# A change to a kernel

A Trainium2 kernel in Tile for eight cores. Each change is traced through the code before it is run; then its result is given, and at the end why.

## The inputs

From the reference program:

~~~python
D_MODEL = 1024
BATCH = 1
SEQ = 1024
DEPTH = 1
GRID_W = 64
CTX_LEN = 256
D_HYENA = D_MODEL // 2
SHORT_CONV = 3
FILTER_BANDS = 16
FILTER_EMB = 1 + 2 * FILTER_BANDS
FILTER_ORDER = 64
DECAY_TARGET = 1e-2
FAST_DECAY_PCT = 0.3
SLOW_DECAY_PCT = 1.5
HEAD_DIM = 64
D_ATTN = D_MODEL // 2
N_HEADS = D_ATTN // HEAD_DIM
N_KV_HEADS = N_HEADS // 4
GQA_GROUP = N_HEADS // N_KV_HEADS
D_KV = N_KV_HEADS * HEAD_DIM
WINDOW = 128
BLOCK = 128
NB_SIDE = WINDOW // BLOCK
KEYS_PER_BLOCK = (2 * NB_SIDE + 1) * BLOCK
ROPE_BASE = 10000.0
NEG_INF = -1e30
N_BRANCHES = 2
IN_SPLITS = (3 * D_HYENA, 3 * D_HYENA + D_ATTN, 3 * D_HYENA + D_ATTN + D_KV, 3 * D_HYENA + D_ATTN + 2 * D_KV)
IN_COLS = IN_SPLITS[-1] + N_BRANCHES * D_MODEL
N_GROUPS = 4
EXPERTS_PER_GROUP = 4
N_EXPERTS = N_GROUPS * EXPERTS_PER_GROUP
TOP_K = 2
D_EXPERT = D_MODEL // 4
LN_EPS = 1e-5
DEEPNORM_ALPHA = (2.0 * DEPTH) ** 0.25
DEEPNORM_BETA = (8.0 * DEPTH) ** -0.25
~~~

The reference program's inputs, by name, type and shape, before any split over the cores:

~~~text
x: bfloat16 [1, 1024, 1024]
c: bfloat16 [1, 1024]
ctx: bfloat16 [1, 256, 1024]
c_ctx: bfloat16 [1024]
ada_w: bfloat16 [1, 1024, 6144]
ada_b: bfloat16 [1, 6144]
w_in: bfloat16 [1, 1024, 4352]
hy_conv_w: bfloat16 [1, 3, 1, 1536]
hy_conv_b: bfloat16 [1, 1536]
hy_w1: bfloat16 [1, 33, 64]
hy_b1: bfloat16 [1, 64]
hy_w2: bfloat16 [1, 64, 64]
hy_b2: bfloat16 [1, 64]
hy_w3: bfloat16 [1, 64, 64]
hy_b3: bfloat16 [1, 64]
hy_w4: bfloat16 [1, 64, 1024]
hy_freq: bfloat16 [1, 64]
hy_bias: bfloat16 [1, 512]
attn_sinks: bfloat16 [1, 8]
w_branch_hy: bfloat16 [1, 512, 1024]
w_branch_attn: bfloat16 [1, 512, 1024]
w_out: bfloat16 [1, 1024, 1024]
ln1_g: bfloat16 [1, 1024]
ln1_b: bfloat16 [1, 1024]
w_group: bfloat16 [1, 1024, 4]
b_group: bfloat16 [1, 4]
w_router: bfloat16 [1, 1024, 16]
b_router: bfloat16 [1, 16]
w_gate_e: bfloat16 [1, 16, 1024, 256]
w_up_e: bfloat16 [1, 16, 1024, 256]
w_down_e: bfloat16 [1, 16, 256, 1024]
ln2_g: bfloat16 [1, 1024]
ln2_b: bfloat16 [1, 1024]
~~~

## The kernel

This version passes the check below. Parts that the changes do not touch are left out, as marked.

~~~python
import math
import ml_dtypes
import numpy as np
import concourse.bass as bass
from concourse import mybir
F32 = mybir.dt.float32
BF = mybir.dt.bfloat16
ACT = mybir.ActivationFunctionType
ALU = mybir.AluOpType
AX = mybir.AxisListType
GROUPS = [list(range(8))]
ALPHA = 2.0 ** 0.25
EPS = 1e-5
L = 1024
NEG = -1e30
def _tables():
    bf = ml_dtypes.bfloat16
    t = {}
    i = np.arange(L, dtype=np.float64)
    ang = np.pi * np.outer(2 * i + 1, 2 * i + 1) / 4096.0
    t["ctab"] = np.cos(ang).astype(bf)
    phi = np.pi * (i + 0.5) / 2048.0
# ... lines 23 to 38 left out
    col = np.tile(np.arange(64), 16)
    ra = np.concatenate([row[:, None] * inv, col[:, None] * inv], -1)
    ra = np.tile(np.repeat(ra.T, 2, axis=0), (2, 1))
# ... lines 42 to 61 left out
    return t
def input_shard_spec():
    a = ("core_a", "core_b", "hbm")
    return {
        "x": (None, a, None),
        "ctx": (None, a, None),
        "w_gate_e": (None, a, None, None),
        "w_up_e": (None, a, None, None),
        "w_down_e": (None, a, None, None),
    }
def kernel(tc, ins, outs):
# ... lines 73 to 75 left out
    V, S, G, PE, SY = nc.vector, nc.scalar, nc.gpsimd, nc.tensor, nc.sync
    def gather(out, in_, stream, pattern="R p f -> S p R f", **kw):
        with tc.collective(replica_groups=GROUPS, shared_outs=[out], sems=1, stream=stream) as cc:
            inc = cc.remote_dma_broadcast_einops(out, in_, remote_sem=cc.sems[0], **(kw or {"repeat": pattern}))
            cc.wait_inc(cc.sems[0], inc, acquire=[out])
    with tc.sbuf_pool(name="cpool", bufs=1) as cp, tc.sbuf_pool(name="work", bufs=2) as wp, \
            tc.psum_pool(name="ps", bufs=4) as pp, tc.tile_pool(name="dr", bufs=1, space=bass.MemoryType.DRAM) as dp:
        def sb(shape, dt=BF, name=None, tag=None):
            return cp.tile(shape, dt, name=name, tag=tag or name)
        def bank(dt=F32):
            return pp.tile([128, 512 if dt == F32 else 1024], dt, name="bank", tag="bank")
        adaw = ins["ada_w"][0].rearrange("(p k) n -> p k n", k=8)
        xs = sb([128, 1024], BF, "xs")
        S.dma_start(out=xs[:], in_=ins["x"][0])
        cs = sb([32, 1024], BF, "cs", "s2")
        S.dma_start(out=cs[:], in_=ins["ctx"][0])
        cin = sb([128, 8, 2], BF, "cin")
        SY.dma_start(out=cin[:, :, 0], in_=ins["c"][0].rearrange("(p k) -> p k", k=8))
        SY.dma_start(out=cin[:, :, 1], in_=ins["c_ctx"][:].rearrange("(p k) -> p k", k=8))
        adaA = sb([128, 8, 256], BF, "adaA", "q4")
        SY.dma_start(out=adaA[:], in_=adaw[:, :, bass.ds(pid * 256, 256)])
        adab = sb([1, 768], BF, "adab")
        SY.dma_start(out=adab[:, 0:256], in_=ins["ada_b"][:, bass.ds(pid * 256, 256)])
        cst = sb([128, 5, 128], BF, "cst")
        S.dma_start(out=cst[:], in_=tab["cst"][:])
        ident = cst[:, 0, :]
# ... lines 102 to 105 left out
        SY.dma_start(out=w1b[:], in_=ins["hy_w1"][0])
        zt = sb([97, 512], F32, "zt", "s3")
        SY.dma_start(out=zt[:], in_=tab["zt"][:])
# ... lines 109 to 112 left out
        SY.dma_start(out=w4[0:64], in_=ins["hy_w4"][0].rearrange("k (j c) -> k j c", j=2)[:, :, bass.ds(pid * 64, 64)])
# ... lines 114 to 121 left out
        for dst, off in cols[0:2]:
            SY.dma_start(out=dst, in_=win[:, :, bass.ds(off, 64)])
        def warm(n):
            pw = bank()
            for _ in range(n):
                PE.matmul(pw[:], ident, cst[:, 1:5, :].rearrange("p a b -> p (a b)"), start=True, stop=True)
# ... lines 128 to 142 left out
        def stats(srcs, n=128):
            st = wp.tile([128, 2, 6], F32, name="bnst", tag="bnst")
            for j in range(2):
                V.bn_stats(out=st[0:n, j, :], in_=srcs[j])
            mv = wp.tile([128, 2], F32, name="bnmv", tag="bnmv")
            V.bn_aggr(out=mv[0:n], in_=st[0:n])
            rs = wp.tile([128, 1], F32, name="bnrs", tag="bnrs")
            V.tensor_scalar(out=rs[0:n], in0=mv[0:n, 1:2], scalar1=EPS, scalar2=None, op0=ALU.add)
            G.tensor_tensor(out=rs[0:n], in0=rs[0:n], in1=mhalf[0:n], op=ALU.pow)
            return mv, rs
        def halves(t, n=128):
            return [t[0:n, 0:512], t[0:n, 512:1024]]
        with tc.manual_schedule(engines={mybir.EngineType.PE, mybir.EngineType.DVE, mybir.EngineType.Activation, mybir.EngineType.SP}):
# ... lines 156 to 184 left out
            wG = sb([128, 8, 2, 128], BF, "wG")
# ... lines 186 to 234 left out
            def layer(l, src):
                ps = bank()
                PE.matmul(ps[:], w1f[:] if l == 0 else w2f[:, l - 1, :], src[:], start=True, stop=True)
                a = wp.tile([128, 512], F32, name="fa", tag="w2a")
                V.tensor_scalar(out=a[:], in0=ps[:], scalar1=frq[:], scalar2=fbb[:, l:l + 1], op0=ALU.mult, op1=ALU.add)
                rr = wp.tile([128, 512], F32, name="fr", tag="w2b")
                V.tensor_scalar(out=rr[:], in0=a[:], scalar1=12582912.0, scalar2=12582912.0, op0=ALU.add, op1=ALU.subtract)
                V.tensor_tensor(out=a[:], in0=a[:], in1=rr[:], op=ALU.subtract)
                hdn = wp.tile([128, 512], F32 if l < 2 else BF, name="hdn", tag="hdn")
                S.activation(hdn[:], a[:], ACT.Sin, scale=2 * math.pi)
                return hdn
# ... lines 246 to 253 left out
            evk = [evs[k // 4][:].rearrange("p r (k t) -> p r k t", k=4)[:, :, k % 4, :] for k in range(8)]
            def modulated(k):
                o, i_, s1, s2 = hT[:, k, :].rearrange("p (r t) -> p r t", r=8), evk[k][:, :, 0:128], mod[:, 8 + k, 0:1], mod[:, k, 0:1]
                if k % 4 == 3:
                    S.activation(o, i_, ACT.Identity, bias=s2, scale=s1)
                else:
                    V.tensor_scalar(out=o, in0=i_, scalar1=s1, scalar2=s2, op0=ALU.mult, op1=ALU.add)
# ... lines 261 to 265 left out
            for k in range(8):
                G.tensor_scalar(out=hcT[:, k, :].rearrange("p (r t) -> p r t", r=8), in0=evk[k][:, :, 128:160],
                                scalar1=mod[:, 8 + k, 1:2], scalar2=mod[:, k, 1:2], op0=ALU.mult, op1=ALU.add)
            def proj(w):
                ps = [bank(), bank()]
                for k in range(8):
                    for n in range(2):
                        PE.matmul(ps[n][:], w[:, k, :], hT[:, k, 512 * n:512 * n + 512], start=(k == 0), stop=(k == 7))
                return ps
            def conv(dst, up, c, n):
                t = wp.tile([128, 1024], BF, name="cv", tag="w2b")
                V.tensor_scalar(out=t[0:n], in0=up[0:n, 1:1025], scalar1=c[0:n, 1:2], scalar2=c[0:n, 3:4], op0=ALU.mult, op1=ALU.add)
                V.scalar_tensor_tensor(out=t[0:n], in0=up[0:n, 0:1024], scalar=c[0:n, 0:1], in1=t[0:n], op0=ALU.mult, op1=ALU.add)
                V.scalar_tensor_tensor(out=dst, in0=up[0:n, 2:1026], scalar=c[0:n, 2:3], in1=t[0:n], op0=ALU.mult, op1=ALU.add)
# ... lines 280 to 348 left out
            def rope_(n):
                s_ = slice(512 * n, 512 * n + 512)
                psw = bank()
                PE.matmul(psw[:], cst[:, 1, :], qk[:, s_], start=True, stop=True)
                ta = wp.tile([128, 512], BF, name="ta", tag="xa", bufs=1)
                tb = wp.tile([128, 512], BF, name="tb", tag="xb", bufs=1)
                V.tensor_tensor(out=ta[:], in0=qk[:, s_], in1=rope[:, 0, s_], op=ALU.mult)
                V.tensor_tensor(out=tb[:], in0=psw[:], in1=rope[:, 1, s_], op=ALU.mult)
                V.tensor_tensor(out=rot[:, s_], in0=ta[:], in1=tb[:], op=ALU.add)
                V.tensor_copy(kk[:, s_], rot[64:128, s_])
            tho = sb([128, 8, 256], BF, "tho", "m8a")
            open_ = {}
            def gates(t, u):
                if u == 0:
                    open_[t] = bank()
                pg = open_[t]
                for k in range(8):
                    PE.matmul(pg[:, 256 * u:256 * u + 256], hT[:, k, 128 * (t + u):128 * (t + u) + 128],
                              wG[:, k].rearrange("p j c -> p (j c)"), start=(k == 0), stop=(k == 7))
                if u == 1:
                    S.activation(tho[:, t:t + 2, :], pg[:].rearrange("p (u c) -> p u c", u=2), ACT.Tanh, scale=0.5)
# ... lines 370 to 401 left out
            modd = dp.tile([1, 4096], F32, name="modd")
# ... lines 403 to 411 left out
            def dft(h):
                fp = pp.tile([128, 4, 4, 64], F32, name="fp", tag="sp", bufs=2)
                for kc in range(4):
                    for t in range(8):
                        PE.matmul(fp[:, kc].rearrange("p a c -> p (a c)"), ctab[h][:, t, 128 * kc:128 * kc + 128],
                                  R4[:, t].rearrange("p a c -> p (a c)"), start=(t == 0), stop=(t == 7))
                return fp
            def spectrum(h, fp):
# ... lines 420 to 423 left out
                Hr = wp.tile(sh3, BF, name="Hr", tag="Hr")
                Hi = wp.tile(sh3, BF, name="Hi", tag="Hi")
                t1, t2, t3, t4 = (wp.tile(sh3, F32, name=f"t{i}", tag=f"t{i}", bufs=1) for i in range(4))
# ... lines 427 to 435 left out
                m = [wp.tile(sh3, BF, name=f"m{i}", tag=f"m{i}") for i in range(4)]
# ... lines 437 to 441 left out
                V.tensor_tensor(out=Yz[:, 4 * h:4 * h + 4], in0=m[2][:], in1=m[3][:], op=ALU.subtract)
            def inverse():
                py = [bank(), bank()]
                for kc in range(8):
                    for j, yy in enumerate((Yr, Yz)):
                        for n in range(2):
                            mv_ = ctab[n][:, kc, :] if j == 0 else ctab[1 - n][:, kc, ::-1]
                            PE.matmul(py[n][64 * n:64 * n + 64, :], yy[:, kc, :], mv_, start=(j == 0 and kc == 0), stop=(j == 1 and kc == 7))
                V.tensor_tensor(out=Yc[64:128, 0:4, :], in0=py[0][0:64, :].rearrange("p (a b) -> p a b", b=128),
                                in1=x0l[:].rearrange("p (a b) -> p a b", b=128), op=ALU.mult)
                V.tensor_tensor(out=Yc[64:128, 4:8, :], in0=py[1][64:128, :].rearrange("p (a b) -> p a b", b=128),
                                in1=vx0[64:128, 512:1024].rearrange("p (a b) -> p a b", b=128), op=ALU.mult)
            st = {}
            def blocks(n):
                return [n] + ([n - 1] if n > 0 else []) + ([n + 1] if n < 7 else [])
            def smm(n):
                q = rot[0:64, 128 * n:128 * n + 128]
                sp = pp.tile([128, 1024], F32, name="sp", tag="sp", bufs=2)
                PE.matmul(sp[:, 0:256], q, kc_[:], start=True, stop=True)
                for i, bl in enumerate(blocks(n)):
                    o = 256 + 128 * i
                    PE.matmul(sp[:, o:o + 128], q, kk[:, 128 * bl:128 * bl + 128], start=True, stop=(bl == n))
                    if bl != n:
                        PE.matmul(sp[:, o:o + 128], ident, cst[:, 2 if bl < n else 3, :], start=False, stop=True)
                st["s", n] = sp
            def smx(n):
                sp = st.pop(("s", n))
                nk = 256 + 128 * len(blocks(n))
                mx = wp.tile([128, 1], F32, name="mx", tag="mx")
                V.reduce_max(out=mx[:], in_=sp[:, 0:nk], axis=AX.X)
                nm = wp.tile([128, 1], F32, name="nm", tag="nm")
                V.tensor_scalar(out=nm[:], in0=mx[:], scalar1=-0.125, scalar2=nsink[:], op0=ALU.mult, op1=ALU.min)
                P = wp.tile([128, 640], BF, name="P", tag="P")
                sm = wp.tile([128, 2], F32, name="sm", tag="sm")
                S.activation(P[:, 0:nk], sp[:, 0:nk], ACT.Exp, bias=nm[:], scale=0.125, accum_out=sm[:, 0:1])
                S.activation(sm[:, 1:2], nm[:], ACT.Exp, bias=psink[:])
                st[n] = (P, sm, nk)
            def flip(n):
                P, sm, nk = st[n]
                den = wp.tile([128, 1], F32, name="den", tag="den")
                V.tensor_tensor(out=den[:], in0=sm[:, 0:1], in1=sm[:, 1:2], op=ALU.add)
                V.reciprocal(out=den[:], in_=den[:])
                Pn = wp.tile([128, 640], BF, name="Pn", tag="Pn")
                V.tensor_scalar(out=Pn[:, 0:nk], in0=P[:, 0:nk], scalar1=den[:], scalar2=None, op0=ALU.mult)
                ptp = bank(BF)
                for i in range(nk // 128):
                    PE.transpose(ptp[:, 128 * i:128 * i + 128], Pn[:, 128 * i:128 * i + 128], ident)
                PT = wp.tile([128, 640], BF, name="PT", tag="PT")
                S.copy(PT[:, 0:nk], ptp[:, 0:nk])
                st[n] = PT
            def values(n):
                PT = st.pop(n)
                if n % 4 == 0:
                    st["po"] = bank()
                po = st["po"]
                vals = [vc[:, 0, :], vc[:, 1, :]] + [va[:, bl, :] for bl in blocks(n)]
                for i, vv in enumerate(vals):
                    PE.matmul(po[0:64, 128 * (n % 4):128 * (n % 4) + 128], vv, PT[:, 128 * i:128 * i + 128], start=(i == 0), stop=(i == len(vals) - 1))
                if n % 4 == 3:
                    S.copy(Yc[0:64, n - 3:n + 1, :], po[0:64, :].rearrange("p (a b) -> p a b", b=128))
            f0 = dft(0)
            spectrum(0, f0)
# ... lines 504 to 513 left out
            inverse()
            wbo = sb([128, 2, 8, 1024], BF, "wbo_", "wbo")
            wb, wo = wbo[:, 0], wbo[:, 1]
            SY.dma_start(out=wb[64:128], in_=ins["w_branch_hy"][0].rearrange("(r c) n -> c r n", c=64))
            SY.dma_start(out=wb[0:64], in_=ins["w_branch_attn"][0].rearrange("(r c) n -> c r n", c=64))
            SY.dma_start(out=wo, in_=ins["w_out"][0].rearrange("(k p) n -> p k n", p=128))
            bcs = [sb([128, 2, 1024], F32, f"bc{h}", f"tc{h}") for h in range(2)]
            for h in range(2):
                SY.dma_start(out=bcs[h][:].rearrange("p a n -> p (a n)"), in_=modd[:, 2048 * h:2048 * h + 2048].to_broadcast([128, 2048]))
            g1b, sh2b, sc2b, g2b = bcs[0][:, 0, :], bcs[0][:, 1, :], bcs[1][:, 0, :], bcs[1][:, 1, :]
            g8 = sb([16, 128], BF, "g8")
            SY.dma_start(out=g8[0:8], in_=ins["ln1_g"][0].rearrange("(k p) -> k p", p=128))
            SY.dma_start(out=g8[8:16], in_=ins["ln1_b"][0].rearrange("(k p) -> k p", p=128))
            s8_ = sb([16, 128], F32, "s8_")
            SY.dma_start(out=s8_[:], in_=modd[0, 1024:3072].rearrange("(k p) -> k p", p=128))
            mg = sb([128, 1024], BF, "mg", "s11")
            mgT = sb([128, 8, 128], BF, "mgT", "s12")
            r4 = lambda ap: ap.rearrange("p (a b) -> p a b", b=128)
            we = sb([128, 2, 2, 8, 256], BF, "we", "ht")
            weg, weu = we[:, 0], we[:, 1]
            for e in range(2):
                SY.dma_start(out=weg[:, e], in_=ins["w_gate_e"][0, e].rearrange("(k p) f -> p k f", p=128))
                SY.dma_start(out=weu[:, e], in_=ins["w_up_e"][0, e].rearrange("(k p) f -> p k f", p=128))
            lnp = sb([128, 4, 1024], BF, "lnp", "m8a")
            for j, n in enumerate(["ln1_g", "ln1_b", "ln2_g", "ln2_b"]):
                SY.dma_start(out=lnp[:, j, :], in_=ins[n][:].to_broadcast([128, 1024]))
            g1h = sb([128, 1024], BF, "g1h", "s9")
            g2h = sb([128, 1024], BF, "g2h", "s8")
            fill = {0: (4, 1), 1: (6, 0), 2: (6, 1)}
            for n in range(8):
                if n < 6:
                    smm(n + 2)
                flip(n)
                if n < 6:
                    smx(n + 2)
                if n == 3:
                    S.activation(g1h[:], g1b, ACT.Copy, scale=0.5)
                    V.tensor_scalar(out=sc2b, in0=sc2b, scalar1=1.0, scalar2=None, op0=ALU.add)
                if n == 7:
                    S.copy(g2h[:], g2b)
                if n > 3:
                    V.tensor_tensor(out=wo[:, n - 4, :], in0=wo[:, n - 4, :], in1=g1h[:], op=ALU.mult)
                if n in fill:
                    gates(*fill[n])
                if n > 0:
                    values(n - 1)
            values(7)
        th = sb([128, 8, 2, 128], BF, "th", "big0")
        gather(th[:].rearrange("p r j c -> p r (j c)"), tho[:], "y", rearrange="R p S f -> S p R f")
        Ya = sb([128, 8, 128], BF, "Ya", "s13")
        gather(Ya[:], Yc[:], "x", rearrange="R p S f -> S p R f")
        with tc.manual_schedule(engines={mybir.EngineType.PE, mybir.EngineType.DVE}):
            lh = sb([128, 8, 3], F32, "lh")
            V.memset(lh[:, :, 2], 1.0)
            pgt = bank(BF)
            PE.transpose(pgt[:, 0:16], g8[:], cst[0:16, 0, 0:16])
            V.tensor_copy(lh[:, :, 0:2], pgt[:, 0:16].rearrange("p (a k) -> p k a", k=8))
            psc = bank()
            PE.transpose(psc[:, 0:16], s8_[:], idf[0:16, 0:16])
            sT = sb([128, 16], F32, "sT")
            V.tensor_copy(sT[:, 0:8], psc[:, 0:8])
            V.tensor_scalar(out=sT[:, 8:16], in0=psc[:, 8:16], scalar1=1.0, scalar2=None, op0=ALU.add)
            wm = sb([128, 8, 20], F32, "wm")
            V.tensor_tensor(out=wm[:], in0=wr[:], in1=sT[:, 8:16].unsqueeze(2).to_broadcast([128, 8, 20]), op=ALU.mult)
            wg = sb([128, 8, 20], F32, "wg")
            V.tensor_tensor(out=wg[:], in0=wm[:], in1=lh[:, :, 0:1].to_broadcast([128, 8, 20]), op=ALU.mult)
            prw = bank()
            for k in range(8):
                PE.matmul(prw[0:3, 0:20], lh[:, k, :], wm[:, k, :], start=(k == 0), stop=(k == 7))
            prs = bank()
            for k in range(8):
                PE.matmul(prs[0:1, 0:20], sT[:, k:k + 1], wr[:, k, :], start=(k == 0), stop=(k == 7))
            rows = sb([3, 20], F32, "rows")
            V.tensor_copy(rows[:], prw[0:3, 0:20])
            V.tensor_tensor(out=br[:], in0=br[:], in1=prs[0:1, 0:20], op=ALU.add)
            pco = bank()
            for j in range(3):
                PE.matmul(pco[:, 32 * j:32 * j + 20], idf[0:3, j:j + 1].to_broadcast([3, 128]), rows[:], start=True, stop=True)
            PE.matmul(pco[:, 96:116], onef[:], br[:], start=True, stop=True)
            rcc = sb([128, 4, 20], F32, "rcc")
            V.tensor_copy(rcc[:], pco[:, 0:128].rearrange("p (a b) -> p a b", b=32)[:, :, 0:20])
            for k in range(4, 8):
                V.tensor_tensor(out=wo[:, k, :], in0=wo[:, k, :], in1=g1h[:], op=ALU.mult)
            warm(6)
            br_ = []
            for n in range(2):
                s_ = slice(512 * n, 512 * n + 512)
                ph_, pa_ = bank(), bank()
                for r in range(8):
                    PE.matmul(ph_[:], Ya[64:128, r, :], wb[64:128, r, s_], start=(r == 0), stop=(r == 7))
                    PE.matmul(pa_[:], Ya[0:64, r, :], wb[0:64, r, s_], start=(r == 0), stop=(r == 7))
                br_.append((ph_, pa_))
            for n in range(2):
                s_ = slice(512 * n, 512 * n + 512)
                ph_, pa_ = br_[n]
                ma = wp.tile([128, 512], BF, name="ma", tag="xa", bufs=1)
                mb = wp.tile([128, 512], BF, name="mb", tag="xb", bufs=1)
                V.scalar_tensor_tensor(out=r4(ma[:]), in0=th[:, 4 * n:4 * n + 4, 0, :], scalar=1.0, in1=r4(ph_[:]), op0=ALU.add, op1=ALU.mult)
                V.scalar_tensor_tensor(out=r4(mb[:]), in0=th[:, 4 * n:4 * n + 4, 1, :], scalar=1.0, in1=r4(pa_[:]), op0=ALU.add, op1=ALU.mult)
                V.tensor_tensor(out=mg[:, s_], in0=ma[:], in1=mb[:], op=ALU.add)
            for n in range(2):
                for f in range(2):
                    V.tensor_tensor(out=wed[:, n, f, :], in0=wed[:, n, f, :], in1=g2h[:], op=ALU.mult)
            x1 = sb([128, 1024], F32, "x1", "x1")
            pxo = pp.tile([128, 2, 512], F32, name="pxo", tag="sp", bufs=2)
            for m in range(2):
                for j in range(2):
                    PE.matmul(pxo[:, m, :], cst2[:, 2 + j, :], xs[:, 512 * m:512 * m + 512], start=(j == 0), stop=False)
            for n in range(2):
                pmg = bank(BF)
                for k in range(4):
                    PE.transpose(pmg[:, 128 * k:128 * k + 128], mg[:, 512 * n + 128 * k:512 * n + 128 * k + 128], ident)
                S.copy(mgT[:, 4 * n:4 * n + 4, :], pmg[:, 0:512].rearrange("p (a b) -> p a b", b=128))
                if n == 0:
                    for k in range(4):
                        for m in range(2):
                            PE.matmul(pxo[:, m, :], mgT[:, k, :], wo[:, k, 512 * m:512 * m + 512], start=False, stop=False)
            for m in range(2):
                for k in range(4, 8):
                    PE.matmul(pxo[:, m, :], mgT[:, k, :], wo[:, k, 512 * m:512 * m + 512], start=False, stop=(k == 7))
        xp = sb([128, 1024], F32, "xp", "wG")
        x1T = sb([128, 8, 128], F32, "x1T", "q4")
        for n in range(2):
            S.copy(xp[:, 512 * n:512 * n + 512], pxo[:, n, :])
            pt2 = bank()
            for k in range(4):
                kk_ = 4 * n + k
                PE.transpose(pt2[:, 128 * k:128 * k + 128], xp[:, 128 * kk_:128 * kk_ + 128], idf[:])
            S.copy(x1T[:, 4 * n:4 * n + 4, :], pt2[:].rearrange("p (a b) -> p a b", b=128))
        pr = bank()
        for k in range(8):
            PE.matmul(pr[:, 0:20], x1T[:, k, :], wg[:, k, :], start=(k == 0), stop=(k == 7))
        done = []
        def norm_affine(dst, src_, mul, add):
            mv, rs = stats([src_[:, 0:512], src_[:, 512:1024]])
            done.extend([mv, rs])
            for n in range(2):
                s_ = slice(512 * n, 512 * n + 512)
                V.scalar_tensor_tensor(out=dst[:, s_], in0=src_[:, s_], scalar=mv[:, 0:1], in1=mul[:, s_], op0=ALU.subtract, op1=ALU.mult)
            for n in range(2):
                s_ = slice(512 * n, 512 * n + 512)
                V.scalar_tensor_tensor(out=dst[:, s_], in0=dst[:, s_], scalar=rs[:], in1=add[:, s_], op0=ALU.mult, op1=ALU.add)
        norm_affine(x1, pxo[:].rearrange("p a b -> p (a b)"), lnp[:, 0, :], lnp[:, 1, :])
        mv0, rs0 = done
        lt0 = sb([128, 20], F32, "lt0")
        V.scalar_tensor_tensor(out=lt0[:], in0=rcc[:, 0, :], scalar=mv0[:, 0:1], in1=pr[:, 0:20], op0=ALU.mult, op1=ALU.subtract)
        lt1 = sb([128, 20], F32, "lt1")
        V.scalar_tensor_tensor(out=lt1[:], in0=lt0[:], scalar=rs0[:], in1=rcc[:, 1, :], op0=ALU.mult, op1=ALU.subtract)
        mv, rs = stats(halves(x1))
        lt = sb([128, 20], F32, "lt")
        V.scalar_tensor_tensor(out=lt[:], in0=rcc[:, 2, :], scalar=mv[:, 0:1], in1=lt1[:], op0=ALU.mult, op1=ALU.add)
        nrs = sb([128, 1], F32, "nrs")
        V.tensor_scalar(out=nrs[:], in0=rs[:], scalar1=-1.0, scalar2=None, op0=ALU.mult)
        lg = sb([128, 20], F32, "lg")
        V.scalar_tensor_tensor(out=lg[:], in0=lt[:], scalar=nrs[:], in1=rcc[:, 3, :], op0=ALU.mult, op1=ALU.add)
        gm = sb([128, 1], F32, "gm")
        V.reduce_max(out=gm[:], in_=lg[:, 0:4], axis=AX.X)
        ohb = sb([128, 4], BF, "ohb")
        V.tensor_scalar(out=ohb[:], in0=lg[:, 0:4], scalar1=gm[:], scalar2=None, op0=ALU.is_ge)
        pps = bank()
        PE.matmul(pps[:, 0:4], cst2[:, 1, :], ohb[:], start=True, stop=True)
        PE.matmul(pps[0:1, 8:12], onesb[:, 0:1], ohb[:], start=True, stop=True)
        pmk = sb([128, 4], BF, "pmk")
        V.tensor_tensor(out=pmk[:], in0=pps[:, 0:4], in1=ohb[:], op=ALU.mult)
        perm = []
        for rd in range(2):
            pe_ = sb([128, 4, 64], BF, f"perm{rd}")
            V.tensor_tensor(out=pe_[:], in0=cst2[:, 0, 64 * rd:64 * rd + 64].unsqueeze(1).to_broadcast([128, 4, 64]),
                            in1=pmk[:].unsqueeze(2).to_broadcast([128, 4, 64]), op=ALU.is_equal)
            perm.append(pe_)
        h2 = sb([128, 1024], F32, "h2", "wG")
        h2b = sb([128, 1024], BF, "h2b", "s8")
        for n in range(2):
            s_ = slice(512 * n, 512 * n + 512)
            V.scalar_tensor_tensor(out=h2[:, s_], in0=x1[:, s_], scalar=mv[:, 0:1], in1=sc2b[:, s_], op0=ALU.subtract, op1=ALU.mult)
        for n in range(2):
            s_ = slice(512 * n, 512 * n + 512)
            V.scalar_tensor_tensor(out=h2b[:, s_], in0=h2[:, s_], scalar=rs[:], in1=sh2b[:, s_], op0=ALU.mult, op1=ALU.add)
        mo = sb([128, 7, 2048], BF, "mo", "wbo")
        rcv = [sb([128, 2, 8, 256], BF, f"rcv{rd}", f"big{rd}") for rd in range(2)]
        def spread(rd, h):
            sp = pp.tile([128, 4, 4, 64], F32, name="spm", tag="sp", bufs=2)
            for k in range(4):
                PE.matmul(sp[:, k].rearrange("p g w -> p (g w)"), h2b[:, 128 * (4 * h + k):128 * (4 * h + k) + 128],
                          perm[rd][:].rearrange("p g w -> p (g w)"), start=True, stop=True)
            snd = mo[:, 2 * rd + h, :].rearrange("p (g d k w) -> p g d k w", g=4, d=2, k=4)
            S.copy(snd[:, :, 0], sp[:].rearrange("p k g w -> p g k w"))
        def double(rd, h):
            snd = mo[:, 2 * rd + h, :].rearrange("p (g d f) -> p g d f", g=4, d=2)
            V.tensor_copy(snd[:, :, 1], snd[:, :, 0])
            gather(rcv[rd][:, h], mo[:, 2 * rd + h, :].rearrange("p (s f) -> p s f", s=8), "xy"[h], rearrange="R p S f -> S p R f")
        gsnd = [mo[:, 4, 1024 * rd:1024 * rd + 1024].rearrange("p (s f) -> p s f", s=8) for rd in range(2)]
        grc = sb([128, 2, 8, 128], BF, "grc", "q4")
        def send_gates(rd):
            pg_ = sb([128, 4, 4, 64], BF, f"pgt{rd}", f"s{4 + rd}")
            V.tensor_tensor(out=pg_[:], in0=perm[rd][:].unsqueeze(2).to_broadcast([128, 4, 4, 64]),
                                                in1=gat[:].rearrange("p (g e) -> p g e", e=4).unsqueeze(3).to_broadcast([128, 4, 4, 64]), op=ALU.mult)
            for b in range(2):
                pgb = bank()
                PE.matmul(pgb[:], onesb[:], pg_[:, 2 * b:2 * b + 2].rearrange("p g e w -> p (g e w)"), start=True, stop=True)
                S.copy(gsnd[rd][:, 4 * b:4 * b + 4, :], pgb[:].rearrange("p (s f) -> p s f", s=4))
            gather(grc[:, rd], gsnd[rd], "a", rearrange="R p S f -> S p R f")
        with tc.manual_schedule(engines={mybir.EngineType.DVE, mybir.EngineType.PE}):
            oh = sb([128, 4], F32, "oh")
            V.tensor_scalar(out=oh[:], in0=ohb[:], scalar1=-NEG, scalar2=-NEG, op0=ALU.mult, op1=ALU.subtract)
            ml = sb([128, 16], F32, "ml")
            V.tensor_tensor(out=ml[:].rearrange("p (g e) -> p g e", e=4), in0=lg[:, 4:20].rearrange("p (g e) -> p g e", e=4),
                            in1=oh[:].unsqueeze(2).to_broadcast([128, 4, 4]), op=ALU.add)
            m8 = sb([128, 8], F32, "m8")
            V.max(out=m8[:], in_=ml[:])
            ng = sb([128, 2], F32, "ng")
            V.tensor_scalar(out=ng[:, 0:1], in0=gm[:], scalar1=-1.0, scalar2=None, op0=ALU.mult)
            V.tensor_scalar(out=ng[:, 1:2], in0=m8[:, 0:1], scalar1=-1.0, scalar2=None, op0=ALU.mult)
            eg = sb([128, 4], F32, "eg")
            dn = sb([128, 2], F32, "dn")
            S.activation(eg[:], lg[:, 0:4], ACT.Exp, bias=ng[:, 0:1], accum_out=dn[:, 0:1])
            ee = sb([128, 16], F32, "ee")
            S.activation(ee[:], ml[:], ACT.Exp, bias=ng[:, 1:2])
            spread(0, 0)
            spread(0, 1)
            double(0, 0)
            sel = sb([128, 16], F32, "sel")
            V.scalar_tensor_tensor(out=sel[:], in0=ml[:], scalar=m8[:, 1:2], in1=ee[:], op0=ALU.is_ge, op1=ALU.mult)
            V.reduce_sum(out=dn[:, 1:2], in_=sel[:], axis=AX.X)
            dd = sb([128, 1], F32, "dd")
            V.tensor_tensor(out=dd[:], in0=dn[:, 0:1], in1=dn[:, 1:2], op=ALU.mult)
            V.reciprocal(out=dd[:], in_=dd[:])
            gat = sb([128, 16], BF, "gat")
            V.tensor_scalar(out=gat[:], in0=sel[:], scalar1=dd[:], scalar2=None, op0=ALU.mult)
            double(0, 1)
            warm(3)
            send_gates(0)
            warm(7)
        cnt = sb([1, 4], F32, "cnt")
        V.tensor_copy(cnt[:], pps[0:1, 8:12])
        call = sb([1, 8, 4], F32, "call")
        gather(call[:], cnt[:], "a")
        cmx = sb([1, 1], F32, "cmx")
        V.reduce_max(out=cmx[:], in_=call[:].rearrange("p a b -> p (a b)"), axis=AX.X)
        cmi = sb([1, 1], mybir.dt.int32, "cmi")
        V.tensor_copy(cmi[:], cmx[:])
        hid = [[[sb([128, 512], BF, f"hid{rd}{e}{f}", f"s{[[0, 1, 2, 3], [6, 7, 9, 10]][rd][2 * e + f]}") for f in range(2)] for e in range(2)] for rd in range(2)]
        def up(rd):
            for e in range(2):
                ps = [[bank(), bank()] for f in range(2)]
                for f in range(2):
                    for h in range(2):
                        for j, w in enumerate((weg, weu)):
                            for k in range(4):
                                PE.matmul(ps[f][j][:], w[:, e, 4 * h + k, 128 * f:128 * f + 128],
                                          rcv[rd][:, h, :, 64 * k:64 * k + 64], start=(h == 0 and k == 0), stop=(h == 1 and k == 3))
                for f in range(2):
                    sg = wp.tile([128, 512], BF, name="sg", tag="sg")
                    S.activation(sg[:], ps[f][0][:], ACT.Silu)
                    sgg = wp.tile([128, 512], BF, name="sgg", tag="P")
                    V.tensor_tensor(out=sgg[:].rearrange("p (r w) -> p r w", w=64), in0=sg[:].rearrange("p (r w) -> p r w", w=64),
                                    in1=grc[:, rd, :, 64 * e:64 * e + 64], op=ALU.mult)
                    V.tensor_tensor(out=hid[rd][e][f][:], in0=sgg[:], in1=ps[f][1][:], op=ALU.mult)
        def down(rd, ysnd, c):
            for r2 in range(4):
                pd = bank()
                for u in range(2):
                    R = 2 * r2 + u
                    for i in range(4):
                        for n in range(2):
                            PE.matmul(pd[64 * n:64 * n + 64, 256 * u:256 * u + 256], hid[rd][i // 2][i % 2][:, 64 * R:64 * R + 64],
                                      wed[:, i // 2, i % 2, 512 * n + 256 * c:512 * n + 256 * c + 256], start=(i == 0), stop=(i == 3))
                (S.copy if r2 % 2 == 0 else V.tensor_copy)(ysnd[:, 2 * r2:2 * r2 + 2, :], pd[:].rearrange("p (u f) -> p u f", u=2))
        ys1 = [mo[:, 5 + c, :].rearrange("p (s f) -> p s f", s=8) for c in range(2)]
        for c in range(2):
            G.memset(ys1[c], 0.0)
        yrc1 = sb([128, 2, 8, 256], BF, "yrc1", "tc0")
        up(0)
        for h in range(2):
            spread(1, h)
            double(1, h)
        send_gates(1)
        PT = []
        for rd in range(2):
            ptp = bank(BF)
            for g in range(4):
                for n in range(2):
                    PE.transpose(ptp[64 * n:64 * n + 64, 128 * g:128 * g + 128], perm[rd][:, g, :], ident)
            pt_ = sb([128, 4, 128], BF, f"PTr{rd}")
            S.copy(pt_[:], ptp[:, 0:512].rearrange("p (g t) -> p g t", g=4))
            PT.append(pt_)
        full = nc.values_load(cmi[0:1, 0:1], min_val=0, max_val=128)
        with tc.If(full > 64):
            up(1)
            for c in range(2):
                down(1, ys1[c], c)
        for c in range(2):
            gather(yrc1[:, c], ys1[c], "xy"[c], rearrange="R p S f -> S p R f")
        py = [pp.tile([128, 2, 512], F32, name="pyo", tag="sp", bufs=2) for c in range(2)]
        def combine(rd, yrc, c):
            for R in range(8):
                for n in range(2):
                    PE.matmul(py[c][:, n, 0:256], PT[rd][64 * n:64 * n + 64, R // 2, :], yrc[64 * n:64 * n + 64, c, R, :],
                              start=(rd == 1 and R == 0), stop=(rd == 0 and R == 7))
        ys0 = sb([128, 2, 8, 256], BF, "ys0", "ht")
        yrc0 = sb([128, 2, 8, 256], BF, "yrc0", "big0")
        x2 = sb([128, 2, 2, 256], F32, "x2", "wG")
        st2 = sb([128, 2, 6], F32, "st2")
        cv = lambda ap, c: ap.rearrange("p (n c f) -> p n c f", n=2, c=2)[:, :, c, :]
        for c in range(2):
            down(0, ys0[:, c], c)
            gather(yrc0[:, c], ys0[:, c], "xy"[c], rearrange="R p S f -> S p R f")
        for c in range(2):
            combine(1, yrc1, c)
        for c in range(2):
            combine(0, yrc0, c)
            V.scalar_tensor_tensor(out=x2[:, c], in0=cv(x1[:], c), scalar=ALPHA, in1=py[c][:, :, 0:256], op0=ALU.mult, op1=ALU.add)
            V.bn_stats(out=st2[:, c, :], in_=x2[:, c].rearrange("p n f -> p (n f)"))
        mv2 = sb([128, 2], F32, "mv2")
        V.bn_aggr(out=mv2[:], in_=st2[:])
        rs2 = sb([128, 1], F32, "rs2")
        V.tensor_scalar(out=rs2[:], in0=mv2[:, 1:2], scalar1=EPS, scalar2=None, op0=ALU.add)
        G.tensor_tensor(out=rs2[:], in0=rs2[:], in1=mhalf[:], op=ALU.pow)
        ob = sb([128, 2, 2, 256], BF, "ob", "s8")
        for c in range(2):
            V.scalar_tensor_tensor(out=x2[:, c], in0=x2[:, c], scalar=mv2[:, 0:1], in1=cv(lnp[:, 2, :], c), op0=ALU.subtract, op1=ALU.mult)
        for c in range(2):
            V.scalar_tensor_tensor(out=ob[:, c], in0=x2[:, c], scalar=rs2[:], in1=cv(lnp[:, 3, :], c), op0=ALU.mult, op1=ALU.add)
        for c in range(2):
            oa = sb([128, 8, 512], BF, f"oa{c}", f"big{c}")
            gather(oa[:], ob[:, c].rearrange("p n f -> p (n f)"), "xy"[c])
            for n in range(2):
                (SY if n == 0 else S).dma_start(out=outs[0][0].rearrange("(r p) f -> p r f", p=128)[:, :, 512 * n + 256 * c:512 * n + 256 * c + 256],
                                                in_=oa[:, :, 256 * n:256 * n + 256])
~~~

## The check

Each version is built for the chip and then run in the instruction-level simulator with its race detector on. The run must end, and the outputs must be finite and agree with the reference within bounds. A version can fail by a data race, a semaphore race, a deadlock, NaN or inf, wrong values, a read of memory that it has not written, or a refusal by the build. The simulator fills memory that was never written with NaN and refuses most reads of bytes that still belong to an earlier tile. Tile gives a tile its slot at its first write; tiles of one tag take their slots in the order in which the code first writes them, while other ready work may be reordered; a deadlock over slots is found when the kernel is built.

## Change 1, to the kernel above

~~~diff
--- before.py
+++ after.py
@@ -517,10 +517,9 @@
             SY.dma_start(out=wb[64:128], in_=ins["w_branch_hy"][0].rearrange("(r c) n -> c r n", c=64))
             SY.dma_start(out=wb[0:64], in_=ins["w_branch_attn"][0].rearrange("(r c) n -> c r n", c=64))
             SY.dma_start(out=wo, in_=ins["w_out"][0].rearrange("(k p) n -> p k n", p=128))
-            bcs = [sb([128, 2, 1024], F32, f"bc{h}", f"tc{h}") for h in range(2)]
-            for h in range(2):
-                SY.dma_start(out=bcs[h][:].rearrange("p a n -> p (a n)"), in_=modd[:, 2048 * h:2048 * h + 2048].to_broadcast([128, 2048]))
-            g1b, sh2b, sc2b, g2b = bcs[0][:, 0, :], bcs[0][:, 1, :], bcs[1][:, 0, :], bcs[1][:, 1, :]
+            g1b, g2b = (sb([128, 1024], F32, f"bc{h}", f"tc{h}") for h in range(2))
+            for t, o in ((g1b, 0), (g2b, 3072)):
+                SY.dma_start(out=t[:], in_=modd[:, o:o + 1024].to_broadcast([128, 1024]))
             g8 = sb([16, 128], BF, "g8")
             SY.dma_start(out=g8[0:8], in_=ins["ln1_g"][0].rearrange("(k p) -> k p", p=128))
             SY.dma_start(out=g8[8:16], in_=ins["ln1_b"][0].rearrange("(k p) -> k p", p=128))
@@ -547,10 +546,9 @@
                 if n < 6:
                     smx(n + 2)
                 if n == 3:
-                    S.activation(g1h[:], g1b, ACT.Copy, scale=0.5)
-                    V.tensor_scalar(out=sc2b, in0=sc2b, scalar1=1.0, scalar2=None, op0=ALU.add)
+                    S.activation(g1h[:], g1b[:], ACT.Copy, scale=0.5)
                 if n == 7:
-                    S.copy(g2h[:], g2b)
+                    S.copy(g2h[:], g2b[:])
                 if n > 3:
                     V.tensor_tensor(out=wo[:, n - 4, :], in0=wo[:, n - 4, :], in1=g1h[:], op=ALU.mult)
                 if n in fill:
@@ -562,7 +560,7 @@
         gather(th[:].rearrange("p r j c -> p r (j c)"), tho[:], "y", rearrange="R p S f -> S p R f")
         Ya = sb([128, 8, 128], BF, "Ya", "s13")
         gather(Ya[:], Yc[:], "x", rearrange="R p S f -> S p R f")
-        with tc.manual_schedule(engines={mybir.EngineType.PE, mybir.EngineType.DVE}):
+        with tc.manual_schedule(engines={mybir.EngineType.PE, mybir.EngineType.DVE, mybir.EngineType.Activation}):
             lh = sb([128, 8, 3], F32, "lh")
             V.memset(lh[:, :, 2], 1.0)
             pgt = bank(BF)
@@ -592,9 +590,25 @@
             PE.matmul(pco[:, 96:116], onef[:], br[:], start=True, stop=True)
             rcc = sb([128, 4, 20], F32, "rcc")
             V.tensor_copy(rcc[:], pco[:, 0:128].rearrange("p (a b) -> p a b", b=32)[:, :, 0:20])
+            shb = sb([128, 8], BF, "shb")
+            V.tensor_copy(shb[:], sT[:, 0:8])
+            pbe = bank()
+            for j in range(2):
+                for e in range(2):
+                    for f in range(2):
+                        q = 4 * j + 2 * e + f
+                        for k in range(8):
+                            PE.matmul(pbe[:, q:q + 1], we[:, j, e, k, 128 * f:128 * f + 128], shb[:, k:k + 1], start=(k == 0), stop=(k == 7))
+            ebias = sb([128, 2, 2, 2], F32, "ebias")
+            V.tensor_copy(ebias[:], pbe[:, 0:8].rearrange("p (j e f) -> p j e f", j=2, e=2))
             for k in range(4, 8):
                 V.tensor_tensor(out=wo[:, k, :], in0=wo[:, k, :], in1=g1h[:], op=ALU.mult)
-            warm(6)
+            for k in range(8):
+                if k < 5:
+                    S.activation(we[:, :, :, k, :], we[:, :, :, k, :], ACT.Copy, scale=sT[:, 8 + k:9 + k])
+                else:
+                    V.tensor_scalar(out=we[:, :, :, k, :], in0=we[:, :, :, k, :], scalar1=sT[:, 8 + k:9 + k], scalar2=None, op0=ALU.mult)
+            warm(3)
             br_ = []
             for n in range(2):
                 s_ = slice(512 * n, 512 * n + 512)
@@ -664,6 +678,11 @@
         V.scalar_tensor_tensor(out=lt[:], in0=rcc[:, 2, :], scalar=mv[:, 0:1], in1=lt1[:], op0=ALU.mult, op1=ALU.add)
         nrs = sb([128, 1], F32, "nrs")
         V.tensor_scalar(out=nrs[:], in0=rs[:], scalar1=-1.0, scalar2=None, op0=ALU.mult)
+        nmr = sb([128, 1], F32, "nmr")
+        V.tensor_tensor(out=nmr[:], in0=mv[:, 0:1], in1=nrs[:], op=ALU.mult)
+        h2b = sb([128, 1024], BF, "h2b", "s8")
+        for n in range(2):
+            S.activation(h2b[:, 512 * n:512 * n + 512], x1[:, 512 * n:512 * n + 512], ACT.Identity, bias=nmr[:], scale=rs[:])
         lg = sb([128, 20], F32, "lg")
         V.scalar_tensor_tensor(out=lg[:], in0=lt[:], scalar=nrs[:], in1=rcc[:, 3, :], op0=ALU.mult, op1=ALU.add)
         gm = sb([128, 1], F32, "gm")
@@ -681,14 +700,6 @@
             V.tensor_tensor(out=pe_[:], in0=cst2[:, 0, 64 * rd:64 * rd + 64].unsqueeze(1).to_broadcast([128, 4, 64]),
                             in1=pmk[:].unsqueeze(2).to_broadcast([128, 4, 64]), op=ALU.is_equal)
             perm.append(pe_)
-        h2 = sb([128, 1024], F32, "h2", "wG")
-        h2b = sb([128, 1024], BF, "h2b", "s8")
-        for n in range(2):
-            s_ = slice(512 * n, 512 * n + 512)
-            V.scalar_tensor_tensor(out=h2[:, s_], in0=x1[:, s_], scalar=mv[:, 0:1], in1=sc2b[:, s_], op0=ALU.subtract, op1=ALU.mult)
-        for n in range(2):
-            s_ = slice(512 * n, 512 * n + 512)
-            V.scalar_tensor_tensor(out=h2b[:, s_], in0=h2[:, s_], scalar=rs[:], in1=sh2b[:, s_], op0=ALU.mult, op1=ALU.add)
         mo = sb([128, 7, 2048], BF, "mo", "wbo")
         rcv = [sb([128, 2, 8, 256], BF, f"rcv{rd}", f"big{rd}") for rd in range(2)]
         def spread(rd, h):
@@ -703,7 +714,7 @@
             V.tensor_copy(snd[:, :, 1], snd[:, :, 0])
             gather(rcv[rd][:, h], mo[:, 2 * rd + h, :].rearrange("p (s f) -> p s f", s=8), "xy"[h], rearrange="R p S f -> S p R f")
         gsnd = [mo[:, 4, 1024 * rd:1024 * rd + 1024].rearrange("p (s f) -> p s f", s=8) for rd in range(2)]
-        grc = sb([128, 2, 8, 128], BF, "grc", "q4")
+        grc = [sb([128, 8, 128], BF, f"grc{rd}", ("s13", "s12")[rd]) for rd in range(2)]
         def send_gates(rd):
             pg_ = sb([128, 4, 4, 64], BF, f"pgt{rd}", f"s{4 + rd}")
             V.tensor_tensor(out=pg_[:], in0=perm[rd][:].unsqueeze(2).to_broadcast([128, 4, 4, 64]),
@@ -712,7 +723,7 @@
                 pgb = bank()
                 PE.matmul(pgb[:], onesb[:], pg_[:, 2 * b:2 * b + 2].rearrange("p g e w -> p (g e w)"), start=True, stop=True)
                 S.copy(gsnd[rd][:, 4 * b:4 * b + 4, :], pgb[:].rearrange("p (s f) -> p s f", s=4))
-            gather(grc[:, rd], gsnd[rd], "a", rearrange="R p S f -> S p R f")
+            gather(grc[rd][:], gsnd[rd], "a", rearrange="R p S f -> S p R f")
         with tc.manual_schedule(engines={mybir.EngineType.DVE, mybir.EngineType.PE}):
             oh = sb([128, 4], F32, "oh")
             V.tensor_scalar(out=oh[:], in0=ohb[:], scalar1=-NEG, scalar2=-NEG, op0=ALU.mult, op1=ALU.subtract)
@@ -741,9 +752,18 @@
             gat = sb([128, 16], BF, "gat")
             V.tensor_scalar(out=gat[:], in0=sel[:], scalar1=dd[:], scalar2=None, op0=ALU.mult)
             double(0, 1)
-            warm(3)
             send_gates(0)
-            warm(7)
+            PT = {}
+            def transposed(rd):
+                ptp = bank(BF)
+                for g in range(4):
+                    for n in range(2):
+                        PE.transpose(ptp[64 * n:64 * n + 64, 128 * g:128 * g + 128], perm[rd][:, g, :], ident)
+                pt_ = sb([128, 4, 128], BF, f"PTr{rd}")
+                S.copy(pt_[:], ptp[:, 0:512].rearrange("p (g t) -> p g t", g=4))
+                PT[rd] = pt_
+            transposed(0)
+            warm(8)
         cnt = sb([1, 4], F32, "cnt")
         V.tensor_copy(cnt[:], pps[0:1, 8:12])
         call = sb([1, 8, 4], F32, "call")
@@ -764,11 +784,11 @@
                                           rcv[rd][:, h, :, 64 * k:64 * k + 64], start=(h == 0 and k == 0), stop=(h == 1 and k == 3))
                 for f in range(2):
                     sg = wp.tile([128, 512], BF, name="sg", tag="sg")
-                    S.activation(sg[:], ps[f][0][:], ACT.Silu)
+                    S.activation(sg[:], ps[f][0][:], ACT.Silu, bias=ebias[:, 0, e, f:f + 1])
                     sgg = wp.tile([128, 512], BF, name="sgg", tag="P")
                     V.tensor_tensor(out=sgg[:].rearrange("p (r w) -> p r w", w=64), in0=sg[:].rearrange("p (r w) -> p r w", w=64),
-                                    in1=grc[:, rd, :, 64 * e:64 * e + 64], op=ALU.mult)
-                    V.tensor_tensor(out=hid[rd][e][f][:], in0=sgg[:], in1=ps[f][1][:], op=ALU.mult)
+                                    in1=grc[rd][:, :, 64 * e:64 * e + 64], op=ALU.mult)
+                    V.scalar_tensor_tensor(out=hid[rd][e][f][:], in0=ps[f][1][:], scalar=ebias[:, 1, e, f:f + 1], in1=sgg[:], op0=ALU.add, op1=ALU.mult)
         def down(rd, ysnd, c):
             for r2 in range(4):
                 pd = bank()
@@ -779,61 +799,55 @@
                             PE.matmul(pd[64 * n:64 * n + 64, 256 * u:256 * u + 256], hid[rd][i // 2][i % 2][:, 64 * R:64 * R + 64],
                                       wed[:, i // 2, i % 2, 512 * n + 256 * c:512 * n + 256 * c + 256], start=(i == 0), stop=(i == 3))
                 (S.copy if r2 % 2 == 0 else V.tensor_copy)(ysnd[:, 2 * r2:2 * r2 + 2, :], pd[:].rearrange("p (u f) -> p u f", u=2))
-        ys1 = [mo[:, 5 + c, :].rearrange("p (s f) -> p s f", s=8) for c in range(2)]
-        for c in range(2):
-            G.memset(ys1[c], 0.0)
-        yrc1 = sb([128, 2, 8, 256], BF, "yrc1", "tc0")
         up(0)
-        for h in range(2):
-            spread(1, h)
-            double(1, h)
-        send_gates(1)
-        PT = []
-        for rd in range(2):
-            ptp = bank(BF)
-            for g in range(4):
-                for n in range(2):
-                    PE.transpose(ptp[64 * n:64 * n + 64, 128 * g:128 * g + 128], perm[rd][:, g, :], ident)
-            pt_ = sb([128, 4, 128], BF, f"PTr{rd}")
-            S.copy(pt_[:], ptp[:, 0:512].rearrange("p (g t) -> p g t", g=4))
-            PT.append(pt_)
-        full = nc.values_load(cmi[0:1, 0:1], min_val=0, max_val=128)
-        with tc.If(full > 64):
-            up(1)
-            for c in range(2):
-                down(1, ys1[c], c)
-        for c in range(2):
-            gather(yrc1[:, c], ys1[c], "xy"[c], rearrange="R p S f -> S p R f")
-        py = [pp.tile([128, 2, 512], F32, name="pyo", tag="sp", bufs=2) for c in range(2)]
-        def combine(rd, yrc, c):
-            for R in range(8):
-                for n in range(2):
-                    PE.matmul(py[c][:, n, 0:256], PT[rd][64 * n:64 * n + 64, R // 2, :], yrc[64 * n:64 * n + 64, c, R, :],
-                              start=(rd == 1 and R == 0), stop=(rd == 0 and R == 7))
-        ys0 = sb([128, 2, 8, 256], BF, "ys0", "ht")
+        ys0 = sb([128, 2, 8, 256], BF, "ys0", "tc1")
         yrc0 = sb([128, 2, 8, 256], BF, "yrc0", "big0")
         x2 = sb([128, 2, 2, 256], F32, "x2", "wG")
         st2 = sb([128, 2, 6], F32, "st2")
         cv = lambda ap, c: ap.rearrange("p (n c f) -> p n c f", n=2, c=2)[:, :, c, :]
+        def combine(rd, yrc, c):
+            py = pp.tile([128, 2, 512], F32, name="pyo", tag="sp", bufs=2)
+            for R in range(8):
+                for n in range(2):
+                    PE.matmul(py[:, n, 0:256], PT[rd][64 * n:64 * n + 64, R // 2, :], yrc[64 * n:64 * n + 64, c, R, :],
+                              start=(R == 0), stop=(R == 7))
+            return py
         for c in range(2):
             down(0, ys0[:, c], c)
             gather(yrc0[:, c], ys0[:, c], "xy"[c], rearrange="R p S f -> S p R f")
+        full = nc.values_load(cmi[0:1, 0:1], min_val=0, max_val=128)
+        with tc.If(full > 64):
+            for h in range(2):
+                spread(1, h)
+                double(1, h)
+            send_gates(1)
+            transposed(1)
+            up(1)
+            yrc1 = sb([128, 2, 8, 256], BF, "yrc1", "tc0")
+            for c in range(2):
+                ys1 = mo[:, 5 + c, :].rearrange("p (s f) -> p s f", s=8)
+                down(1, ys1, c)
+                gather(yrc1[:, c], ys1, "xy"[c], rearrange="R p S f -> S p R f")
+            for c in range(2):
+                py = combine(1, yrc1, c)
+                V.scalar_tensor_tensor(out=cv(x1[:], c), in0=py[:, :, 0:256], scalar=1.0 / ALPHA, in1=cv(x1[:], c), op0=ALU.mult, op1=ALU.add)
         for c in range(2):
-            combine(1, yrc1, c)
-        for c in range(2):
-            combine(0, yrc0, c)
-            V.scalar_tensor_tensor(out=x2[:, c], in0=cv(x1[:], c), scalar=ALPHA, in1=py[c][:, :, 0:256], op0=ALU.mult, op1=ALU.add)
+            py = combine(0, yrc0, c)
+            V.scalar_tensor_tensor(out=x2[:, c], in0=cv(x1[:], c), scalar=ALPHA, in1=py[:, :, 0:256], op0=ALU.mult, op1=ALU.add)
             V.bn_stats(out=st2[:, c, :], in_=x2[:, c].rearrange("p n f -> p (n f)"))
         mv2 = sb([128, 2], F32, "mv2")
         V.bn_aggr(out=mv2[:], in_=st2[:])
         rs2 = sb([128, 1], F32, "rs2")
         V.tensor_scalar(out=rs2[:], in0=mv2[:, 1:2], scalar1=EPS, scalar2=None, op0=ALU.add)
         G.tensor_tensor(out=rs2[:], in0=rs2[:], in1=mhalf[:], op=ALU.pow)
+        nm2 = sb([128, 1], F32, "nm2")
+        V.tensor_scalar(out=nm2[:], in0=mv2[:, 0:1], scalar1=rs2[:], scalar2=-1.0, op0=ALU.mult, op1=ALU.mult)
         ob = sb([128, 2, 2, 256], BF, "ob", "s8")
+        xn2 = sb([128, 2, 2, 256], BF, "xn2", "s9")
         for c in range(2):
-            V.scalar_tensor_tensor(out=x2[:, c], in0=x2[:, c], scalar=mv2[:, 0:1], in1=cv(lnp[:, 2, :], c), op0=ALU.subtract, op1=ALU.mult)
-        for c in range(2):
-            V.scalar_tensor_tensor(out=ob[:, c], in0=x2[:, c], scalar=rs2[:], in1=cv(lnp[:, 3, :], c), op0=ALU.mult, op1=ALU.add)
+            S.activation(xn2[:, c], x2[:, c], ACT.Identity, bias=nm2[:], scale=rs2[:])
+            V.tensor_tensor(out=xn2[:, c], in0=xn2[:, c], in1=cv(lnp[:, 2, :], c), op=ALU.mult)
+            V.tensor_tensor(out=ob[:, c], in0=xn2[:, c], in1=cv(lnp[:, 3, :], c), op=ALU.add)
         for c in range(2):
             oa = sb([128, 8, 512], BF, f"oa{c}", f"big{c}")
             gather(oa[:], ob[:, c].rearrange("p n f -> p (n f)"), "xy"[c])
~~~

### Trace

1. The diff, in order.
   - `bcs` becomes `g1b`, `g2b`, [128,1024] F32 on tags tc0 and tc1. The shift and scale broadcasts go.
   - At n==3 the `sc2b` increment goes. The `g1h` and `g2h` sources become tiles.
   - Activation joins the second manual region.
   - New: `shb`, a PSUM bank `pbe`, `ebias`, an in-place scale of `we`, and `warm(3)` for `warm(6)`.
   - New `nmr`. `h2b` (s8) is written by ScalarE. `h2` (wG) is removed.
   - `grc` splits into tags s13 and s12.
   - `transposed(0)` moves into the third region, with `warm(8)`.
   - `up` takes `ebias` in Silu and in the product.
   - Round 1, its gathers and its combine move under `tc.If`. `ys0` moves from ht to tc1.
   - The final norm uses `nm2` and `xn2` (s9).

2. Broadcasts. The old views were columns 0, 1024, 2048 and 3072 of `modd`. The new offsets 0 and 3072 give g1 and g2. Nothing printed still reads `sh2b` or `sc2b`. `(sb(...) for h in range(2))` unpacks to two explicitly named tiles. They are 4 KiB on tags whose previous `bcs` tiles were 8 KiB, so no slot grows.

3. Does the folded bias have the right index? `s8_` holds `modd[0,1024:3072]` as 16 rows of 128. After the transpose, `sT[:,k]` is shift feature 128k+p, and `sT[:,8+k]` is 1 plus its scale. `we` is loaded with "(k p) f -> p k f", the same feature order. For q=0 (j=e=f=0), eight matmuls take `we[:,0,0,k,0:128]` and `shb[:,k:k+1]` into column 0. For q=5 (j=1,e=0,f=1) they fill column 5, and q=7 fills column 7. The view `(j e f)` gives back the same q. So `ebias[p,j,e,f]` is the sum of weight times shift for hidden unit 128f+p.

4. Do eight groups in one bank spoil each other? Each group finishes k=7 before the next group's start. The Trainium skill's PSUM page says `first_mm` clears bits over the bank and not data, and that a later start harms only a group still open. None is open, so columns 0 to 7 keep their sums.

5. In-place scaling. The bias matmuls read the unscaled `we` and stand earlier in the code. The scale writes must follow those reads, which is a tracked WAR on one tile. ScalarE takes k=0..4 and VectorE k=5..7, disjoint slices with three free dimensions, and the pointer scalar is [128,1] F32 in SBUF. The ScalarE page allows scale as a per-partition pointer. The page mentions special operand handling for Copy without details, so a builder objection here is unconfirmed. All writers of `we` precede `up(0)`.

6. Does making Activation ordered in region two create a cycle? ScalarE order is five scales, then two `mgT` copies. The scales need `sT` and the completed bias matmuls. The copies need the `pmg` transposes, whose `mg` comes from VectorE after its own scales. VectorE's `ebias` copy waits only on PE work earlier in order. Banks run pgt, psc, prw, prs, pco, pbe, pw, then four for `br_`, over four slots. Every earlier bank's last reader stands before the bank that needs its slot; `pbe` is read into `ebias` before `br_`. No cycle.

7. `h2b`. nrs = -rs, and nmr = mean*nrs = -mean*rs. Identity with scale rs and bias nmr gives (x1-mean)*rs. `x1` is complete after `norm_affine`, since `stats(halves(x1))` reads it. Multiplying by scaled weights plus `ebias` equals the old modulated input times weights. `h2b` takes s8 after `g2h`, whose last readers are the `wed` products.

8. Empty dispatch slots now give Silu(bias), not Silu(0). Do they leak? `pg_` is perm times gate, so the broadcast sum in `grc` is 0 for such a slot. Then `sgg`=0 and (0+bias)*0=0. In the product, `ps[f][1]` is the only PSUM tensor input, and the scalar is an SBUF pointer. Closed.

9. `grc[0]` on s13 follows `Ya`, last read by the branch matmuls. `grc[1]` on s12 follows `mgT`, last read by the `pxo` matmuls. All three shapes are 2 KiB. Remote writers are gated by `shared_outs=[out]`.

10. Third region banks: `pps` stays live until `cnt`. After it come pgb, pgb, ptp, pw; before they were pw, pgb, pgb, pw. Even if pw must wait for the slot of `pps`, the `cnt` copy on VectorE does not need the warm matmuls. `transposed(0)` reads `perm[0]`, written earlier, and its ScalarE copy frees ptp.

11. With the branch not taken, is anything read unwritten? `yrc1`, `PT[1]`, `grc[1]`, `hid[1]` and `rcv[1]` are written and read only inside it. `PT[0]` is written outside, and `x1` stays whole. `combine(0)` opens its own groups with start=(R==0), so removing the zero contribution is exact. n=0 and n=1 go to different banks, from row halves 0-63 and 64-127.

12. With the branch taken: `spread(1,h)` reads `h2b` before `ob` takes s8. `we` is still live because `ys0` left ht. `down(1)` fills all eight sections of `ys1`, r2=0..3 writing pairs (0,1) to (6,7), so the removed memset is not needed. x1 += py/ALPHA, and then ALPHA*x1+py0 is the wanted sum. `cv(x1)` and `py[:, :, 0:256]` are both [128,2,256].

13. Can cores disagree about the branch and hang in its gathers? `full` comes from `cmi`, the maximum over `call`, gathered from all eight cores, so all decide alike. The new feature is collectives, with their remote semaphore waits, inside `tc.If`. Each gather opens and waits on its own `cc.sems[0]` inside the block, and later gathers on x and y open their own. How the builder reconciles remote counts on a skipped path is not shown; this stays a residual risk.

14. `ys0` is 2*8*256*2 = 8 KiB on tc1, the size of the old `bcs[1]`; `g2b` is last read into `g2h`. `xn2` on s9 comes after `g1h` and `hid[1]`, in code order. nm2 = mean*rs*-1, and xn2*g+b is the layer norm. Both final VectorE operations have SBUF inputs on full partitions.

15. Weighing: the arithmetic, slot order and initialisation all close. The riskiest new accesses are the gathers under `tc.If`; the shared `full` and their own in-block waits keep them matched. What remains is builder support for them (race or deadlock) and, less, the Copy operand. The forecast is a pass.

Verdict before the run: it passes the check (chance of passing: 71 in 100).

### Result

The version passed the check.

## Why change 1 passed

A near version deadlocked:

~~~text
concourse.bass_interp.DeadlockException: Deadlock detected!
Tile ys0_1601 (needed by I-1622, InstTensorCopy from kernel.py::801) is waiting for a slot of tag 'ht' of pool 'cpool' (bufs=1); all of that tag's slots are held by we_831.
Tile bank_1681 (needed by I-1682, InstMatmult from kernel.py::799) is waiting for a slot of tag 'bank' (without tag= or offset=, a tile's tag is its name) of pool 'ps' (bufs=4); all of that tag's slots are held by bank_1605, bank_1623, bank_1641, bank_1659.
If the tiles on a line above must be live at the same time, raise bufs= for their tag or give some of them another tag.
[cut]
~~~

From that version to this one:

~~~diff
--- before.py
+++ after.py
@@ -801,5 +801,5 @@
                 (S.copy if r2 % 2 == 0 else V.tensor_copy)(ysnd[:, 2 * r2:2 * r2 + 2, :], pd[:].rearrange("p (u f) -> p u f", u=2))
         up(0)
-        ys0 = sb([128, 2, 8, 256], BF, "ys0", "ht")
+        ys0 = sb([128, 2, 8, 256], BF, "ys0", "tc1")
         yrc0 = sb([128, 2, 8, 256], BF, "yrc0", "big0")
         x2 = sb([128, 2, 2, 256], F32, "x2", "wG")
~~~

The easiest place to break is the slot of `ys0`. The change moves the rest of round 1 under the If, where `up(1)` and `down(1)` already stood, and puts `down(0, ys0[:, c], c)` before `with tc.If(full > 64):`. Inside that block `up(1)` still reads `weg` and `weu`, views of `we`, which sits on tag "ht". So `we` cannot be released until after the block, while `ys0` is first written before it.

The line that keeps this right is `ys0 = sb([128, 2, 8, 256], BF, "ys0", "tc1")`. The earlier tile of tc1 is `g2b`, last read by `S.copy(g2h[:], g2b[:])`, long before.

The near version differs only in that tag. Its message says `ys0_1601` waits for a slot of tag 'ht', held by `we_831`. The copy out of `pd` in `down` then cannot run, so banks are not freed, and `bank_1681` finds all four slots held; likely these are the `pd` banks of `down(0)`. The release of `we` lies behind the If, whose code follows `down(0)`.

The rule, from the message and the stated slot order: with bufs=1 a tile gets its slot only when all accesses of the earlier tile, here up to the reads inside the If, are done. In the kernel before the change, "ht" was safe because `up(1)` preceded `down(0)`.

On a chip. No chip run of this version is shown, and a pass in the simulator leaves that open.

The trace in hindsight. The forecast was right. Step 12 decided it: "`we` is still live because `ys0` left ht", with step 14 closing tc1 through `g2b`'s last read. Step 13's "Each gather opens and waits on its own `cc.sems[0]` inside the block", and with it the "in-block waits" of step 15, is false as written: `cc.wait_inc` only declares the count and executes nothing. This core's later accesses of the buffer in `acquire=[out]` wait, here among others the reads in `up(1)` and `combine(1, yrc1, c)` inside the arm. The doubts left open in step 5 (Copy with a pointer scale) and step 13 (gathers under `tc.If`) are settled for the build and simulator only, and in the simulator step 13's only for the side of the branch that the run took. For step 13, arms may announce different totals, and a dependent after the join waits for the largest.

To carry over. When a change moves a tile's first write ahead of a conditional block, check that the block does not still read the earlier tile of the same bufs=1 tag.
